# A change to a kernel

A Trainium2 kernel in Tile. Each change is traced through the code before it is run; then its result is given, and at the end why.

## The inputs

From the reference program:

~~~python
D_MODEL = 1024
BATCH = 1
SEQ = 512
DEPTH = 2
GRID_W = 64
CTX_LEN = 256
Q_BLOCK = 128
EPS = 1e-6
ROPE_THETA = 10000.0
DA_HEADS = 4
DA_QK_DIM = 64
DA_V_DIM = 2 * DA_QK_DIM
DA_WIDTH = DA_HEADS * DA_V_DIM
GQ_HEADS = 8
GQ_KV_HEADS = 2
GQ_GROUP = GQ_HEADS // GQ_KV_HEADS
GQ_DIM = 128
GQ_WIDTH = GQ_HEADS * GQ_DIM
HY_WIDTH = 512
HY_ORDER = 2
HY_SHORT = 3
HY_EMB = 33
HY_BANDS = (HY_EMB - 1) // 2
HY_FFN = 64
HY_TARGET = 1e-2
HY_FAST_PCT = 0.3
HY_SLOW_PCT = 1.5
HY_MAX_DECAY = math.log(HY_TARGET) / HY_FAST_PCT
HY_MIN_DECAY = math.log(HY_TARGET) / HY_SLOW_PCT
HY_U = (HY_ORDER + 1) * HY_WIDTH
D_MIX = DA_WIDTH + GQ_WIDTH + HY_WIDTH
COL_SIZES = (DA_HEADS * 2 * DA_QK_DIM, DA_HEADS * 2 * DA_QK_DIM, DA_WIDTH, DA_WIDTH,
             GQ_WIDTH, GQ_KV_HEADS * GQ_DIM, GQ_KV_HEADS * GQ_DIM, GQ_WIDTH,
             HY_U, HY_WIDTH)
D_IN = sum(COL_SIZES)
kernel_name = 'hymba_style_diffattn_gqa_hyena_dit'
_drawn_inputs = setup_inputs
def setup_inputs(seed: int = 0) -> dict:
    key = jax.random.key(seed)
    ks = jax.random.split(key, 27)
    f32 = jnp.float32
    def nrm(k, shape, s):
        return s * jax.random.normal(k, shape, f32)
    def gain(k, shape):
        return 1.0 + 0.02 * jax.random.normal(k, shape, f32)
    D = D_MODEL
    return {
        'x': nrm(ks[0], (BATCH, SEQ, D), 1.0),
        'c': nrm(ks[1], (BATCH, D), 1.0),
        'ctx': nrm(ks[2], (BATCH, CTX_LEN, D), 1.0),
        'c_ctx': nrm(ks[3], (D,), 1.0),
        'ada_w': nrm(ks[4], (DEPTH, D, 3 * D), D ** -0.5),
        'ada_b': nrm(ks[5], (DEPTH, 3 * D), 0.01),
        'norm_g': gain(ks[6], (DEPTH, D)),
        'w_in': nrm(ks[7], (DEPTH, D, D_IN), D ** -0.5),
        'w_out': nrm(ks[8], (DEPTH, D_MIX, D), D_MIX ** -0.5),
        'da_lambda': nrm(ks[9], (DEPTH, 4, DA_QK_DIM), 0.1),
        'da_subln_g': gain(ks[10], (DEPTH, DA_V_DIM)),
        'gq_q_g': gain(ks[11], (DEPTH, GQ_DIM)),
        'gq_k_g': gain(ks[12], (DEPTH, GQ_DIM)),
        'gq_out_g': gain(ks[13], (DEPTH, GQ_WIDTH)),
        'hy_short_w': nrm(ks[14], (DEPTH, HY_SHORT, HY_U), HY_SHORT ** -0.5),
        'hy_short_b': nrm(ks[15], (DEPTH, HY_U), 0.01),
        'hy_w1': nrm(ks[16], (DEPTH, HY_EMB, HY_FFN), HY_EMB ** -0.5),
        'hy_b1': nrm(ks[17], (DEPTH, HY_FFN), 0.1),
        'hy_w2': nrm(ks[18], (DEPTH, HY_FFN, HY_FFN), HY_FFN ** -0.5),
        'hy_b2': nrm(ks[19], (DEPTH, HY_FFN), 0.1),
        'hy_w3': nrm(ks[20], (DEPTH, HY_FFN, HY_FFN), HY_FFN ** -0.5),
        'hy_b3': nrm(ks[21], (DEPTH, HY_FFN), 0.1),
        'hy_w4': nrm(ks[22], (DEPTH, HY_FFN, 2 * HY_WIDTH), HY_FFN ** -0.5),
        'hy_freq': gain(ks[23], (DEPTH, HY_FFN)),
        'hy_bias': nrm(ks[24], (DEPTH, HY_WIDTH), 1.0),
        'hy_out_g': gain(ks[25], (DEPTH, HY_WIDTH)),
        'final_g': gain(ks[26], (D,)),
    }
def setup_inputs(seed=0):
    import zlib
    import numpy as np
    out = dict(_drawn_inputs(seed))
    spreads = {}
    factors = {'ada_b': 3.191,
     'norm_g': 3.629,
     'da_lambda': 5.247,
     'da_subln_g': 8.0,
     'gq_q_g': 8.0,
     'gq_k_g': 8.0,
     'gq_out_g': 6.063,
     'hy_short_b': 8.0,
     'hy_freq': 7.374,
     'hy_out_g': 8.0,
     'final_g': 2.787}
    for name, (base, spread) in spreads.items():
        noise = np.random.default_rng([zlib.crc32(name.encode()), seed]).standard_normal(out[name].shape)
        drawn = base * np.exp(spread * noise) if base else spread * noise
        out[name] = __import__('jax').numpy.asarray(drawn.astype(out[name].dtype))
    for name, factor in factors.items():
        out[name] = (out[name] * factor).astype(out[name].dtype)
    return out
~~~

## The kernel

This version passes the check below. Parts that the changes do not touch are left out, as marked.

~~~python
import math
from collections import deque
from contextlib import ExitStack
import numpy as np
import concourse.bass as bass
import concourse.tile as tile
from concourse import mybir
from concourse._compat import with_exitstack
F32 = mybir.dt.float32
F32R = mybir.dt.float32r
AF = mybir.ActivationFunctionType
ALU = mybir.AluOpType
# ... lines 13 to 17 left out
L, LC, D = 512, 256, 1024
# ... lines 19 to 23 left out
GQ_C = [dict(kv=9 * 0 + 5 * g, q=[5 * g + 1, 5 * g + 3], gate=[5 * g + 2, 5 * g + 4]) for g in range(2)]
DA_C = [dict(v=10 + 4 * p, qk=[11 + 4 * p, 12 + 4 * p], gate=13 + 4 * p) for p in range(2)]
HY_C = [dict(xv=18 + 2 * b, xg=19 + 2 * b) for b in range(4)]
C_SUBLN, C_GQO, C_HYO, C_SW, C_SB, C_SKIP, C_NG, C_N = 0, 1, 9, 13, 49, 61, 65, 73
class Background:
# ... lines 29 to 31 left out
    def add(self, gen):
        self.queue.append(gen)
# ... lines 34 to 52 left out
def hybrid_mixer(ctx: ExitStack, tc: tile.TileContext, a, out):
    nc = tc.nc
    ACT, DVE, POOL, PE, SP = nc.scalar, nc.vector, nc.gpsimd, nc.tensor, nc.sync
    cp = ctx.enter_context(tc.tile_pool(name="cp", bufs=1))
    hp = ctx.enter_context(tc.tile_pool(name="hp", bufs=12))
    up = ctx.enter_context(tc.tile_pool(name="up", bufs=20))
    dt = ctx.enter_context(tc.tile_pool(name="dt", bufs=2))
    wp = ctx.enter_context(tc.tile_pool(name="wp", bufs=8))
    rp = ctx.enter_context(tc.tile_pool(name="rp", bufs=2))
    pa = ctx.enter_context(tc.tile_pool(name="pa", bufs=6))
    pt = ctx.enter_context(tc.tile_pool(name="pt", bufs=5))
    tp = ctx.enter_context(tc.tile_pool(name="tp", bufs=5))
    ta = ctx.enter_context(tc.tile_pool(name="ta", bufs=5))
# ... lines 66 to 70 left out
    pS = ctx.enter_context(tc.tile_pool(name="pS", bufs=2, space=PSUM))
    pT = ctx.enter_context(tc.tile_pool(name="pT", bufs=1, space=PSUM))
    pO = ctx.enter_context(tc.tile_pool(name="pO", bufs=1, space=PSUM))
    dr = ctx.enter_context(tc.tile_pool(name="dr", bufs=1, space=DRAM))
    x1d = dr.tile([L, D], F32, tag="x1d", name="x1d")
    c1d = dr.tile([LC, D], F32, tag="c1d", name="c1d")
    yx = [[dr.tile([128, 2, L] if b < 8 else [128, L], F32, tag=f"yx{l}_{b}", name=f"yx{l}_{b}") for b in range(16)]
          for l in range(2)]
    yc = [dr.tile([128, LC], F32, tag=f"yc_{b}", name=f"yc_{b}") for b in range(8, 16)]
    yc = [dr.tile([128, 2, 2, LC], F32, tag=f"yg_{b}", name=f"yg_{b}") for b in range(4)] * 2 + yc
    gd = [dr.tile([128, 768], F32, tag=f"gd{i}", name=f"gd{i}") for i in range(24)]
    gated = [dr.tile([2, D], F32, tag=f"gt{l}", name=f"gt{l}") for l in range(2)]
# ... lines 83 to 96 left out
    for l in range(2):
        t = cp.tile([128, C_N], F32, tag=f"cols{l}", name=f"cols{l}")
        SP.dma_start(t, a["cols"][l])
        cols.append(t)
# ... lines 101 to 118 left out
    def split(pool, tag, src, hi_eng="act", lo_eng="pool", shape=None):
        shape = shape or list(src.shape)
        hi = pool.tile(shape, F32R, tag=tag, name=tag + "h")
        lo = pool.tile(shape, F32R, tag=tag, name=tag + "l")
        if hi_eng == "act":
            ACT.activation(hi, src, AF.Copy)
        else:
            DVE.tensor_copy(hi, src)
        e = POOL if lo_eng == "pool" else DVE
        e.tensor_tensor(out=lo, in0=src, in1=hi.bitcast(F32), op=ALU.subtract)
        return hi, lo
    def table(src):
        t = dt.tile([128] + list(src.shape[1:]), F32R, tag="dt", name="tab")
        POOL.dma_start(t, src)
# ... lines 133 to 135 left out
        DVE.tensor_scalar(out=m, in0=ms, scalar1=scale, scalar2=EPS, op0=ALU.mult, op1=ALU.add)
# ... lines 137 to 140 left out
        DVE.tensor_tensor(out=t, in0=r, in1=r, op=ALU.mult)
        DVE.tensor_tensor(out=t, in0=t, in1=m, op=ALU.mult)
        DVE.tensor_scalar(out=t, in0=t, scalar1=-0.5, scalar2=1.5, op0=ALU.mult, op1=ALU.add)
        r2 = small(n)
        DVE.tensor_tensor(out=r2, in0=r, in1=t, op=ALU.mult)
        return r2
    def sigmoid_into(dst, src):
        ACT.activation(dst, src, AF.Abs)
        ACT.activation(dst, dst, AF.Exp, scale=-1.0)
        ACT.activation(dst, dst, AF.Ln, bias=onec[:dst.shape[0]])
        DVE.scalar_tensor_tensor(out=dst, in0=src, scalar=0.0, in1=dst, op0=ALU.min, op1=ALU.subtract)
# ... lines 152 to 154 left out
    def filter_loads():
        zt = []
        for n in (512, 256):
            z = up.tile([33, n], F32, tag="u", name="zt")
            SP.dma_start(z, a[f"z{n}"])
            zt.append(z)
        ws = []
        for i in range(3):
            w = ta.tile([128, 64] if i else [33, 2, 64], F32, tag="ta", name="wf")
            SP.dma_start(w, a[f"hy_w{i + 1}"])
            ws.append(w)
# ... lines 166 to 168 left out
    def filter_mlps(zt, ws, bc, after):
# ... lines 170 to 173 left out
        for i in range(3):
            w = ws[i]
            hn, sins = [], []
            for sp in range(2):
# ... lines 178 to 186 left out
                v = up.tile([128, n], F32, tag="u", name="v")
                m = up.tile([128, n], F32, tag="u", name="m")
# ... lines 189 to 195 left out
                o = up.tile([128, n], F32, tag="u", name="hmlp")
                with tc.issue_after(after):
                    sins.append(ACT.activation(o[r], v[r], AF.Sin))
                hn.append(o)
            h = hn
        return h, sins
    def filter_gen(l, key, n, h, w4):
# ... lines 203 to 207 left out
        for p in range(2):
# ... lines 209 to 213 left out
            for tt in range(nt * p, nt * p + nt):
                dcs.append(pt.tile([128, 512], F32, tag="pt", name="dc"))
# ... lines 216 to 220 left out
            eps = [pS.tile([128, 2, 512], F32, tag="S", name="EOf") for _ in range(nkb)]
            for t in range(nt):
# ... lines 223 to 225 left out
                for j, ps in enumerate((pf, pb)):
                    PE.matmul(ps, h[n == 256][r, tt * 128:(tt + 1) * 128], w4[j][r], start=True, stop=True)
                dc = dcs[t]
                fw = up.tile([128, 512], F32, tag="u", name="fw")
# ... lines 230 to 232 left out
                bw = up.tile([128, 512], F32, tag="u", name="bw")
# ... lines 234 to 238 left out
                if tt == 0:
                    POOL.tensor_tensor(out=acc, in0=q1, in1=q2, op=ALU.add)
                else:
                    POOL.tensor_tensor(out=q1, in0=q1, in1=q2, op=ALU.add)
                    POOL.tensor_tensor(out=acc, in0=acc, in1=q1, op=ALU.add)
                s = pt.tile([128, 512], F32, tag="pt", name="s")
                POOL.tensor_tensor(out=s, in0=fw, in1=bw, op=ALU.add)
                DVE.tensor_tensor(out=fw, in0=fw, in1=bw, op=ALU.subtract)
                sd = [split(up, "u", s, "act", "dve"), split(up, "u", fw, "act", "dve")]
# ... lines 248 to 257 left out
            for kb in range(nkb):
                for f in range(2):
                    if p == 0:
                        e = up.tile([128, 512], F32, tag="u", name="Ef")
                        ACT.activation(e, eps[kb][:, f], AF.Copy)
                        ev[kb, f] = e
                    else:
# ... lines 265 to 268 left out
                        DVE.tensor_tensor(out=e, in0=e, in1=eps[kb][:, f], op=ALU.subtract)
# ... lines 270 to 279 left out
    def silu_c():
# ... lines 281 to 285 left out
        POOL.memset(cs, 0.0)
        DVE.tensor_tensor(out=cs[:, :, 0:2], in0=ct.rearrange("p (k i) -> p k i", i=2),
                          in1=sg.rearrange("p (k i) -> p k i", i=2), op=ALU.mult)
        return cs, last
    def mod_start(l, cols_):
        t = cp.tile([128, 512], F32, tag="mrow", name="mrow")
        POOL.memset(t, 0.0)
# ... lines 293 to 308 left out
        DVE.tensor_tensor(out=rows, in0=ps, in1=rows, op=ALU.add)
# ... lines 310 to 323 left out
    def mod_load(ks, src):
        tiles = []
        for h, k in enumerate(ks):
# ... lines 327 to 329 left out
            tiles.append(w)
        return tiles
    def mod_add(rows, ks, cs, tiles):
        ps = pO.tile([128, 512], F32, tag="O", name="psm")
        for h, k in enumerate(ks):
# ... lines 335 to 338 left out
        DVE.tensor_tensor(out=rows, in0=ps, in1=rows, op=ALU.add)
    def mod_gen(cs):
# ... lines 341 to 344 left out
        tiles = mod_load(work[0][2], src[False][0])
        yield
        for i, (l, cols_, ks) in enumerate(work):
# ... lines 348 to 355 left out
            elif ks[1] == 7:
# ... lines 357 to 359 left out
                for j in range(2):
                    SP.dma_start(gated[l][:, j * 512:(j + 1) * 512], g[32 * j:32 * j + 2])
            yield
    def gain_tables(l):
        tabs = {}
        craw = tp.tile([128, 4, 64], F32, tag="tp", name="craw")
        SP.dma_start(craw, a["cosG"])
        sraw = tp.tile([128, 4, 64], F32, tag="tp", name="sraw")
        SP.dma_start(sraw, a["sinG"])
        for nm, sc in (("q", 128 ** -0.5), ("k", 1.0)):
            g = lt.tile([128, 128], F32, tag=f"g{nm}", name=f"g{nm}")
            SP.dma_start(g, a[f"g{nm}"][l:l + 1].partition_broadcast(128).rearrange("p o d -> p (o d)"))
# ... lines 372 to 383 left out
    def split2(src, shape):
        t = hp.tile([128, 2] + shape, F32R, tag="h", name="hT")
        DVE.tensor_copy(t[:, 0], src)
        DVE.tensor_tensor(out=t[:, 1], in0=src, in1=t[:, 0].bitcast(F32), op=ALU.subtract)
        return t[:, 0], t[:, 1]
    def make_hT_x(xq, A, B):
        res = []
        for k in range(8):
# ... lines 392 to 394 left out
            h = tp.tile([128, 512], F32, tag="tp", name="hf")
            ACT.activation(h, ps, AF.Identity, bias=B[:, k, 0:1], scale=A[:, k, 0:1])
            res.append(split2(h, [512]))
        return res
    def make_hT_c(cq, A, B):
        res = []
        for kp in range(4):
# ... lines 402 to 407 left out
            h = tp.tile([128, 2, 256], F32, tag="tp", name="hf")
# ... lines 409 to 411 left out
            hi, lo = split2(h, [2, 256])
            res += [(hi[:, 0], lo[:, 0]), (hi[:, 1], lo[:, 1])]
# ... lines 414 to 416 left out
        DVE.tensor_reduce(out=r, in_=s[:, :t * n].rearrange("p (t q) -> p t q", q=n), axis=AX.X, op=ALU.add)
# ... lines 418 to 420 left out
    def load_x0(xd):
        xq = []
        sx = sm.tile([128, 16], F32, tag="sm", name="sx")
        for q in range(4):
            t = pa.tile([128, 4, 256], F32, tag="pa", name="xq")
# ... lines 426 to 429 left out
            else:
                sq = wp.tile([128, 4, 256], F32, tag="w", name="sq0")
                POOL.tensor_tensor(out=sq, in0=t, in1=t, op=ALU.mult)
                DVE.tensor_reduce(out=sx[:, q::4], in_=sq, axis=AX.X, op=ALU.add)
            xq.append(t)
        return xq, row_sums(sx, 4, 4)
    def scale_x(xq, ss, n):
        r = rsqrt_cols(ss, n, 1.0 / D)
        for q, x in enumerate(xq):
            e = DVE if q % 2 else POOL
            e.tensor_tensor(out=x, in0=x, in1=r.unsqueeze(2).to_broadcast(list(x.shape)), op=ALU.mult)
    def load_c0(cd):
        cq = []
        sc = sm.tile([128, 16], F32, tag="sm", name="sc")
        for q in range(2):
            t = pa.tile([128, 2, 512], F32, tag="pa", name="cq")
# ... lines 446 to 448 left out
            cq.append(t)
        scale_x(cq, row_sums(sc, 2, 2), 2)
        return cq
    def wload(src):
        raw = rp.tile([128, 4, 256], F32, tag="raw", name="raw")
        SP.dma_start(raw, src)
        return split(wp, "w", raw, "act", "pool")
    def wchunk(l, ch):
        return [wload(a["w_in"][l, ch, :, 4 * j:4 * j + 4]) for j in range(2)]
    def layer(l, hx, hc, tabs, late):
        full = l == 0
# ... lines 460 to 463 left out
        def proj_tok(W, pair):
# ... lines 465 to 467 left out
            for i in range(2):
                for k in range(8):
                    Wh, Wl = W[k // 4]
# ... lines 471 to 473 left out
        def proj_feat(W, mb, isx):
# ... lines 475 to 479 left out
            for k in range(8):
                Wh, Wl = W[k // 4]
# ... lines 482 to 484 left out
        def gates(W, b0):
            for mb in range(2):
                for isx in ([True, False] if full else [True]):
                    n = L if isx else LC
                    ps = proj_feat(W, mb, isx)
                    t = tp.tile([128, n], F32, tag="tp", name="sg")
# ... lines 491 to 493 left out
        def evac_split(dh, dl, ps):
            ACT.activation(dh, ps, AF.Copy)
            return DVE.tensor_tensor(out=dl, in0=ps, in1=dh.bitcast(F32), op=ALU.subtract)
        def norm_rope(ps, H, pair, tab):
            g, C, S = tab
            v = ps.rearrange("p t (h d) -> p t h d", d=128)
            t1 = tp.tile([128, 2, H, 128], F32, tag="tp", name="t1")
            sq = tp.tile([128, 2, H, 128], F32, tag="tp", name="sq")
            ACT.activation(sq, v, AF.Square)
# ... lines 503 to 506 left out
            else:
                t2 = tp.tile([128, 2, H, 128], F32, tag="tp", name="t2")
# ... lines 509 to 516 left out
                POOL.tensor_tensor(out=t1, in0=t1, in1=t2, op=ALU.add)
            ss = small(2 * H)
            DVE.tensor_reduce(out=ss, in_=sq.rearrange("p t h d -> p (t h) d"), axis=AX.X, op=ALU.add)
# ... lines 520 to 524 left out
        nq, ng = (7, 4) if full else (4, 2)
        qpairs = [0, 1, 2] if full else [0, 1]
        def softmax_scores(qstat, keys, klist):
            n = 256 * len(klist)
            S = pS.tile([128, 1024], F32, tag="S", name="S")
            for i, kp in enumerate(klist):
                ops = keys(kp)
                for j, (w, m) in enumerate([(qstat[si], mo) for si, mo in ops]):
# ... lines 533 to 535 left out
            P = pa.tile([128, 768], F32, tag="pa", name="P")
# ... lines 537 to 541 left out
        def pv(aa, klist, vget):
            O = pO.tile([128, 256], F32, tag="O", name="O")
            for i, kp in enumerate(klist):
# ... lines 545 to 558 left out
        def yslice(j, b):
            return yx[l][b][:, j * 256:(j + 1) * 256] if j < 2 else yc[b][:, :]
# ... lines 561 to 564 left out
        def token_rms(acc, width):
            nt = 6 if full else 4
# ... lines 567 to 580 left out
        def hyena_xv(b):
            sides = [True, False] if full else [True]
            if full and b % 2 == 0:
                hu[b // 2] = up.tile([128, 2, 256], F32, tag="u", name="uc")
            W = wchunk(l, HY_C[b]["xv"])
            for isx in sides:
                n = L if isx else LC
                t = []
                for mb in range(2):
                    ps = proj_feat(W, mb, isx)
                    c = tp.tile([128, n], F32, tag="tp", name="cv")
                    conv(ps, n, 4 + 4 * mb + b, c)
                    t.append(c)
                u = up.tile([128, 512], F32, tag="u", name="ux") if isx else hu[b // 2][:, b % 2]
                hu[b, isx] = u
                POOL.tensor_tensor(out=u, in0=t[0], in1=t[1], op=ALU.mult)
                SP.dma_start(hyd[4 * l + b][isx]["u"], u)
        def hyena_xg(b):
            W = wchunk(l, HY_C[b]["xg"])
            for isx in [True, False] if full else [True]:
                n = L if isx else LC
                ps = proj_feat(W, 0, isx)
                t = tp.tile([128, n], F32, tag="tp", name="cx")
                conv(ps, n, b, t)
                SP.dma_start(hyd[4 * l + b][isx]["x"], t)
                ps = proj_feat(W, 1, isx)
                t = tp.tile([128, n], F32, tag="tp", name="sgt")
# ... lines 608 to 610 left out
        def hyena_chain(hf):
            u = {(bb, s): hu[2 * hf + bb, s] for bb in range(2) for s in ([True, False] if full else [True])}
            def uT_tiles(isx):
                hv = 2 if isx else 1
                res = []
                for p in range(2):
                    T = pT.tile([128, hv, 256], F32, tag="T", name="uT")
                    for hh in range(hv):
                        for bb in range(2):
                            PE.transpose(T[:, hh, bb * 128:(bb + 1) * 128],
                                         u[bb, isx][:, 256 * hh + p:256 * hh + 256:2], ident)
                    h = up.tile([128, hv, 256], F32R, tag="u", name="uTh")
                    lo = up.tile([128, hv, 256], F32R, tag="u", name="uTl")
                    evac_split(h, lo, T)
                    res.append((h, lo))
                return res
            def spectral(EO, sp):
                Es = pt.tile([128, 2, 256], F32, tag="pt", name="Es")
                ACT.activation(Es, EO[:, 0], AF.Copy)
                UW = pa.tile([128, 2, 2, 256], F32, tag="pa", name="UW")
                H = pa.tile([128, 4, 256], F32, tag="pa", name="H")
                SP.dma_start(H, sp[:, :, hf * 256:(hf + 1) * 256])
                for i in range(2):
                    X = UW[:, i]
                    DVE.tensor_tensor(out=X, in0=Es, in1=EO[:, 1], op=ALU.subtract if i else ALU.add)
                    m2 = pt.tile([128, 2, 256], F32, tag="pt", name="m2")
                    POOL.tensor_tensor(out=m2, in0=X, in1=H[:, 2 * i + 1:2 * i + 2].to_broadcast([128, 2, 256]),
                                       op=ALU.mult)
                    DVE.tensor_tensor(out=X, in0=X, in1=H[:, 2 * i:2 * i + 1].to_broadcast([128, 2, 256]), op=ALU.mult)
                    DVE.tensor_tensor(out=X[:, 0], in0=X[:, 0], in1=m2[:, 1], op=ALU.subtract)
                    DVE.tensor_tensor(out=X[:, 1], in0=X[:, 1], in1=m2[:, 0], op=ALU.add)
                return UW[:, 0], UW[:, 1]
            def zsplit(src, lo_eng):
                z = pa.tile([128, 2, 2, 256], F32R, tag="pa", name="Z")
                ACT.activation(z[:, 0], src, AF.Copy)
                lo_eng.tensor_tensor(out=z[:, 1], in0=src, in1=z[:, 0].bitcast(F32), op=ALU.subtract)
                return z[:, 0], z[:, 1]
            def finish(ps, b, bb, isx):
# ... lines 649 to 655 left out
                POOL.tensor_tensor(out=us, in0=us, in1=col(l, C_SKIP + b).to_broadcast([128, n]), op=ALU.mult)
# ... lines 657 to 669 left out
                else:
                    sq = pt.tile([128, n], F32, tag="pt", name="sq")
                    ACT.activation(sq, o, AF.Square)
                    POOL.tensor_tensor(out=asl, in0=asl, in1=sq, op=ALU.add)
# ... lines 674 to 676 left out
                SP.dma_start(yx[l][12 + b][:, :] if isx else yc[12 + b][:, :], y)
# ... lines 678 to 680 left out
            for kb in range(2):
                EO = pS.tile([128, 2, 2, 256], F32, tag="S", name="EO")
# ... lines 683 to 690 left out
                for p in range(2):
                    z = pt.tile([128, 2, 256], F32, tag="pt", name="z")
                    DVE.tensor_tensor(out=z, in0=Y, in1=Yp, op=ALU.subtract if p else ALU.add)
                    Z[kb, p] = zsplit(z, POOL if p else DVE)
                yield
            yps = pS.tile([128, 2, 2, 256], F32, tag="S", name="yps")
            for p in range(2):
                tb = [table(a["inv512"][p, f]) for f in range(2)]
                for bb in range(2):
                    for kb in range(2):
                        for f in range(2):
                            zh, zl = Z[kb, p]
                            th, tl = tb[f]
                            mm3(yps[:, bb, p], zh[:, f, bb * 128:(bb + 1) * 128], zl[:, f, bb * 128:(bb + 1) * 128],
                                th[:, kb], tl[:, kb], kb == 0 and f == 0, kb == 1 and f == 1)
                yield
            for bb in range(2):
                finish(yps[:, bb], 2 * hf + bb, bb, True)
                yield
            if full:
# ... lines 711 to 713 left out
                EO = pS.tile([128, 2, 2, 256], F32, tag="S", name="EO")
# ... lines 715 to 722 left out
                yps = pS.tile([128, 2, 2, 256], F32, tag="S", name="yps")
                for bb in range(2):
                    for i in range(2):
                        for f in range(2):
                            mm3(yps[:, bb, 0], Z[i][0][:, f, bb * 128:(bb + 1) * 128], Z[i][1][:, f, bb * 128:(bb + 1) * 128],
                                tb[i][0][:, f], tb[i][1][:, f], i == 0 and f == 0, i == 1 and f == 1)
                yield
                for bb in range(2):
                    finish(yps[:, bb, 0], 2 * hf + bb, bb, False)
# ... lines 732 to 735 left out
        for hf in range(2):
# ... lines 737 to 739 left out
            if hf == 0 and full:
# ... lines 741 to 743 left out
                hyena_xg(1)
        hyena_xg(2)
        hyena_xg(3)
        accG = rr.tile([128, 768], F32, tag="rr", name="accG")
        def gq_att(g, c, kT, V, qT):
            for j in qpairs:
                for hh in range(2):
                    head = 4 * g + 2 * c + hh
                    if j != 1:
                        slow.tick()
                    kl_ = klist_of(j)
                    gt = gate_tile(head, j)
                    aa = []
                    for i in range(2):
                        qs = [qT[j][0][:, hh, i * 128:(i + 1) * 128], qT[j][1][:, hh, i * 128:(i + 1) * 128]]
                        P, rs, n = softmax_scores(
                            qs, lambda kp: [(0, kT[kp][0]), (0, kT[kp][1]), (1, kT[kp][0])], kl_)
                        if i:
                            DVE.tensor_scalar(out=P[:, :n], in0=P[:, :n], scalar1=rs, scalar2=None, op0=ALU.mult)
                        else:
                            POOL.tensor_tensor(out=P[:, :n], in0=P[:, :n], in1=rs.to_broadcast([128, n]),
                                               op=ALU.mult)
                        aa.append(P)
                    O = pv(aa, kl_, lambda kp, kk: (V[kp][0][:, kk], V[kp][1][:, kk]))
                    asl = accG[:, j * 256:(j + 1) * 256]
                    if head == 0:
                        ACT.activation(asl, O, AF.Square)
                    else:
                        sq = ta.tile([128, 256], F32, tag="ta", name="sq")
                        ACT.activation(sq, O, AF.Square)
                        POOL.tensor_tensor(out=asl, in0=asl, in1=sq, op=ALU.add)
                    y = ta.tile([128, 256], F32, tag="ta", name="y")
                    DVE.scalar_tensor_tensor(out=y, in0=O, scalar=col(l, C_GQO + head), in1=gt,
                                             op0=ALU.mult, op1=ALU.mult)
                    yp = split(ta, "ta", y)
                    for i in range(2):
                        dst = yx[l][head][:, i, j * 256:(j + 1) * 256] if j < 2 else yc[head // 2][:, i, head % 2]
                        SP.dma_start(dst, yp[i].bitcast(F32))
                    yield
            if g == 1 and c == 1:
                rms["G"] = token_rms(accG, 1024)
        for g in range(2):
            W = wchunk(l, GQ_C[g]["kv"])
            kT, V = {}, {}
            for p in pairs:
                ps = proj_tok(W, p)
                vv = up.tile([128, 2, 2, 128], F32R, tag="u", name="vv")
                vh, vl = vv[:, 0], vv[:, 1]
                evac_split(vh, vl, ps[:, :, 128:256])
                V[p] = (vh, vl)
                kr = norm_rope(ps[:, :, 0:128], 1, p, tabs["k"])
                T = ps.rearrange("p t d -> p (t d)")[:, 0:256]
                for t in range(2):
                    PE.transpose(T[:, t * 128:(t + 1) * 128], kr[:, t], ident)
                kk = up.tile([128, 2, 256], F32R, tag="u", name="kk")
                kh, kl = kk[:, 0], kk[:, 1]
                evac_split(kh, kl, T)
                kT[p] = (kh, kl)
            for c in range(2):
                W = wchunk(l, GQ_C[g]["q"][c])
                qT = {}
                for p in qpairs:
                    ps = proj_tok(W, p)
                    qr = norm_rope(ps, 2, p, tabs["q"])
                    T = ps
                    for h in range(2):
                        for t in range(2):
                            PE.transpose(T[:, h, t * 128:(t + 1) * 128], qr[:, 2 * t + h], ident)
                    qh = up.tile([128, 2, 256], F32R, tag="u", name="qh")
                    ql = up.tile([128, 2, 256], F32R, tag="u", name="ql")
                    evac_split(qh, ql, T)
                    qT[p] = (qh, ql)
                W = wchunk(l, GQ_C[g]["gate"][c])
                gates(W, 4 * g + 2 * c)
                if g == 0 and c == 0:
                    bg.drain()
                    for gen in late[1:]:
# ... lines 821 to 827 stand in the diff
                kl_ = klist_of(j)
                gt = gate_tile(8 + head, j)
                aa = []
                for i in range(2):
                    PP = []
                    for c in range(2):
                        PP.append(softmax_scores(
                            [qs[j][:, c, i * 128:(i + 1) * 128]],
                            lambda kp: [(0, kH[kp][:, c]), (0, kL[kp][:, c])], kl_))
                    (P0, r0, n), (P1, r1, _) = PP
                    rl = stat1()
                    DVE.tensor_tensor(out=rl, in0=r1, in1=neg_lam[l], op=ALU.mult)
                    ACT.activation(P1[:, :n], P1[:, :n], AF.Copy, scale=rl)
                    DVE.scalar_tensor_tensor(out=P0[:, :n], in0=P0[:, :n], scalar=r0, in1=P1[:, :n],
                                             op0=ALU.mult, op1=ALU.add)
                    aa.append(P0)
                O = pv(aa, kl_, lambda kp, kk: (V[kp][0][:, kk, hh * 128:(hh + 1) * 128],
                                                V[kp][1][:, kk, hh * 128:(hh + 1) * 128]))
                sq = ta.tile([128, 256], F32, tag="ta", name="sq")
                ACT.activation(sq, O, AF.Square)
                y = ta.tile([128, 256], F32, tag="ta", name="y")
                DVE.scalar_tensor_tensor(out=y, in0=O, scalar=subln[l], in1=gt,
                                         op0=ALU.mult, op1=ALU.mult)
                ms = pO.tile([128, 256], F32, tag="O", name="ms")
# ... lines 852 to 859 stand in the diff
            V = {}
            for p in pairs:
                ps = proj_tok(W, p)
                vh = up.tile([128, 2, 256], F32R, tag="u", name="vh")
                vl = up.tile([128, 2, 256], F32R, tag="u", name="vl")
                evac_split(vh, vl, ps)
                V[p] = (vh, vl)
            if pr == 0:
                gates(wchunk(l, DA_C[0]["gate"]), 8)
            for hh in range(2):
                head = 2 * pr + hh
                if head == 1:
                    gates(wchunk(l, DA_C[1]["gate"]), 10)
                W = wchunk(l, DA_C[pr]["qk"][hh])
                qs, kH, kL = {}, {}, {}
                for p in (0, 1):
                    ps = proj_tok(W, p)
                    qd = [tp.tile([128, 4, 2, 64], F32, tag="tp", name="qd") for _ in range(2)]
                    v = ps.rearrange("p t (c d) -> p t c d", d=64)
                    t1 = tp.tile([128, 2, 4, 64], F32, tag="tp", name="t1")
                    t2 = tp.tile([128, 2, 4, 64], F32, tag="tp", name="t2")
                    cb = cosD[:, 2 * p:2 * p + 2].unsqueeze(2).to_broadcast([128, 2, 4, 32])
                    sb = sinD[:, 2 * p:2 * p + 2].unsqueeze(2).to_broadcast([128, 2, 4, 32])
                    for h in range(2):
                        d, s = slice(32 * h, 32 * h + 32), slice(32 - 32 * h, 64 - 32 * h)
                        DVE.tensor_tensor(out=t1[:, :, :, d], in0=v[:, :, :, d], in1=cb, op=ALU.mult)
                        DVE.tensor_tensor(out=t2[:, :, :, d], in0=v[:, :, :, s], in1=sb, op=ALU.mult)
                    for t in range(2):
                        for h in range(2):
                            d = slice(32 * h, 32 * h + 32)
                            e = DVE if t else POOL
                            e.tensor_tensor(out=qd[t][:, :, :, d],
                                            in0=t1[:, t, :, d].unsqueeze(2).to_broadcast([128, 4, 2, 32]),
                                            in1=t2[:, t, :, d].unsqueeze(2).to_broadcast([128, 4, 2, 32]),
                                            op=ALU.add if h else ALU.subtract)
                    for qk in range(2):
                        T = ps
                        for c in range(2):
                            for t in range(2):
                                PE.transpose(T[:, c, t * 128:(t + 1) * 128],
                                             qd[t][:, 2 * qk + c].rearrange("p a d -> p (a d)"), ident)
                        if qk == 0:
                            st = up.tile([128, 2, 256], F32R, tag="u", name="qs")
                            ACT.activation(st, T, AF.Copy, scale=0.125)
                            DVE.scalar_tensor_tensor(out=st[64:128], in0=T[64:128], scalar=0.125,
                                                     in1=st[64:128].bitcast(F32), op0=ALU.mult, op1=ALU.subtract)
                            qs[p] = st
                        else:
                            kh = up.tile([128, 2, 256], F32R, tag="u", name="kH")
                            kl = up.tile([128, 2, 256], F32R, tag="u", name="kL")
                            evac_split(kh, kl, T)
                            kH[p], kL[p] = kh, kl
                if full:
                    ps = proj_feat(W, 0, False)
                    st = up.tile([128, 2, 256], F32R, tag="u", name="qs")
                    ACT.activation(st[0:64, 0], ps[0:64], AF.Copy, scale=0.125)
                    ACT.activation(st[0:64, 1], ps[64:128], AF.Copy, scale=0.125)
                    ACT.activation(st[64:128, 1], ps[64:128], AF.Copy, scale=0.125)
                    for c in range(2):
                        r = slice(64 * c, 64 * c + 64)
                        DVE.scalar_tensor_tensor(out=st[64:128, c], in0=ps[r], scalar=0.125,
                                                 in1=st[r, c].bitcast(F32), op0=ALU.mult, op1=ALU.subtract)
                    qs[2] = st
                ps = proj_feat(W, 1, False)
                kh = up.tile([128, 2, 256], F32R, tag="u", name="kH")
                kl = up.tile([128, 2, 256], F32R, tag="u", name="kL")
                for c in range(2):
                    r = slice(64 * c, 64 * c + 64)
                    for d in (c, 1 - c):
                        ACT.activation(kh[64 * d:64 * d + 64, c], ps[r], AF.Copy)
                    for d in (1 - c, c):
                        DVE.tensor_tensor(out=kl[64 * d:64 * d + 64, c], in0=ps[r], in1=kh[r, c].bitcast(F32),
                                          op=ALU.subtract)
                kH[2], kL[2] = kh, kl
                att.add(da_att(head, hh, V, qs, kH, kL))
                att.spread(len(qpairs), {0: nq, 1: 3 + nq - ng, 2: nq - ng, 3: 1}[head])
# ... lines 936 to 942 stand in the diff
                t = hp.tile([128, 2] + shape, F32R, tag="h", name="yT")
            elif i < 14:
                t = dt.tile([128, 2] + shape, F32R, tag="dt", name="yT")
            else:
                t = None
            h, lo = (t[:, 0], t[:, 1]) if t is not None else [up.tile([128] + shape, F32R, tag="u", name="yT")
                                                             for _ in range(2)]
            ACT.activation(h, src, AF.Copy)
            (POOL if i < 12 else DVE).tensor_tensor(out=lo, in0=src, in1=h.bitcast(F32), op=ALU.subtract)
            return h, lo
        ny = 0
        for b in order[:8]:
            t = hp.tile([128, 2, 512], F32R, tag="h", name="yT")
            POOL.dma_start(t, yx[l][b][:, :, :])
            yt[b, True] = (t[:, 0], t[:, 1])
            ny += 1
            if full and b % 2 == 1:
                t = hp.tile([128, 2, 2, 256], F32R, tag="h", name="yT")
                POOL.dma_start(t, yc[b // 2][:, :, :, :])
# ... lines 962 to 991 stand in the diff
                    v = pS.tile([128, 4, 256], F32, tag="S", name="px")
                    acc = [v[:, slot[i]] for i in range(n)]
                stop = {}
                for first in range(0, n, 2):
                    for j in js:
                        for i in range(first, min(first + 2, n)):
                            t = ts[i]
                            tk = t if t < 4 else t - 4
                            for kk in range(4):
                                yh, yl = yt[order[4 * j + kk], t < 4]
                                st = j == js[0] and kk == 0
                                ins = mm3(acc[i], yh[:, tk * 128:(tk + 1) * 128], yl[:, tk * 128:(tk + 1) * 128],
                                          W[j][0][:, kk], W[j][1][:, kk], st, j == js[-1] and kk == 3)
                                if st and i >= 2:
                                    in_order(ins[0], stop[i - 2])
# ... lines 1007 to 1017 stand in the diff
                        DVE.scalar_tensor_tensor(out=pms[i], in0=acc[i], scalar=rH[:, t:t + 1], in1=pms[i],
# ... lines 1019 to 1025 stand in the diff
                DVE.tensor_tensor(out=pm, in0=pm, in1=gr[:, t // 4], op=ALU.mult)
# ... lines 1027 to 1038 stand in the diff
                    ct = pa.tile([128, 2, 512], F32, tag="pa", name="cq")
                    SP.dma_start(ct, a["ctx"][:, q * 256:(q + 2) * 256].rearrange("(t p) n -> p t n", p=128))
                    cq.append(ct)
                cv = cq[-1][:, :, (q % 2) * 256:(q % 2) * 256 + 256]
            xq.append(xt)
            if full:
# ... lines 1045 to 1058 stand in the diff
        return xq, sx
    cs, last = silu_c()
    mlp = filter_loads()
    h = []
    w4 = []
    f0 = filter_gen(0, "0x", 512, h, w4)
    for j in range(2):
        w = up.tile([128, 512], F32, tag="u", name="w4")
        SP.dma_start(w, a["hy_w4"][:, j * 512:(j + 1) * 512])
        w4.append(w)
    next(f0)
    xq, ssx = load_x0(a["x"])
    hl, sins = filter_mlps(*mlp, last.ins)
    h += hl
    rows = mod_rows0(cs)
    with tc.issue_after(sins[0].ins), tc.issue_after(sins[1].ins):
        pre = ACT.preload_act_table_set(ACT_SET)
    ctx.enter_context(tc.issue_after(pre.ins))
    scale_x(xq, ssx, 4)
    next(f0)
    next(f0)
    mods = [mod_finish(0, rows, pj, "pj"), None]
    hx = make_hT_x(xq, *mods[0])
    cq = load_c0(a["ctx"])
    hc = make_hT_c(cq, *mods[0])
    neg_lam = []
    subln = []
    for l in range(2):
        lam_init = 0.8 - 0.6 * math.exp(-0.3 * l)
        lb = tp.tile([128, 4, 64], F32, tag="tp", name="lb")
        SP.dma_start(lb, a["da_lambda"][l].partition_broadcast(128))
        pr = tp.tile([128, 2, 64], F32, tag="tp", name="pr")
        lv = lb.rearrange("p (a b) d -> p a b d", b=2)
        DVE.tensor_tensor(out=pr, in0=lv[:, :, 0, :], in1=lv[:, :, 1, :], op=ALU.mult)
        s2 = small(2)
        DVE.tensor_reduce(out=s2, in_=pr, axis=AX.X, op=ALU.add)
        ACT.activation(s2, s2, AF.Exp)
        nl = cp.tile([128, 1], F32, tag=f"nl{l}", name=f"nl{l}")
        DVE.tensor_tensor(out=nl, in0=s2[:, 1:2], in1=s2[:, 0:1], op=ALU.subtract)
        DVE.tensor_scalar(out=nl, in0=nl, scalar1=-lam_init, scalar2=None, op0=ALU.add)
        neg_lam.append(nl)
        sg = cp.tile([128, 1], F32, tag=f"sl{l}", name=f"sl{l}")
        DVE.tensor_scalar(out=sg, in0=col(l, C_SUBLN), scalar1=1.0 - lam_init, scalar2=None, op0=ALU.mult)
        subln.append(sg)
    cosD = cp.tile([128, 4, 32], F32, tag="cosD", name="cosD")
    SP.dma_start(cosD, a["cosD"])
    sinD = cp.tile([128, 4, 32], F32, tag="sinD", name="sinD")
    SP.dma_start(sinD, a["sinD"])
    bg.add(f0)
    bg.add(filter_gen(0, "0c", 256, h, w4))
    late = [filter_gen(1, "1x", 512, h, w4), mod_gen(cs)]
    hx, hc = layer(0, hx, hc, gain_tables(0), late)
    xq, sx = layer(1, hx, hc, gain_tables(1), [])
    fg = pa.tile([128, 1024], F32, tag="pa", name="fg")
    SP.dma_start(fg, a["final_g"].partition_broadcast(128).rearrange("p o d -> p (o d)"))
    for t in range(4):
        ss = small(1)
        DVE.tensor_reduce(out=ss, in_=sx[:, 4 * t:4 * t + 4], axis=AX.X, op=ALU.add)
        r = rsqrt_cols(ss, 1, 1.0 / D)
        for q in range(4):
            DVE.scalar_tensor_tensor(out=xq[q][:, t], in0=xq[q][:, t], scalar=r,
                                     in1=fg[:, q * 256:(q + 1) * 256], op0=ALU.mult, op1=ALU.mult)
            SP.dma_start(out[t * 128:(t + 1) * 128, q * 256:(q + 1) * 256], xq[q][:, t])
def _constants():
    c = {}
    def hl(t):
        def rnd(v):
            b = v.astype(np.float32).view(np.uint32).astype(np.uint64)
            return ((b + 0x800) & 0xFFFFF000).astype(np.uint32).view(np.float32)
        hi = rnd(t)
        return np.stack([hi, rnd(t - hi)], -2)
    c["ident"] = np.eye(128, dtype=np.float32)
    def axial(hd):
        rows_n = L // 64
        row = np.repeat(np.arange(rows_n), 64).astype(np.float32)
        colv = np.tile(np.arange(64), rows_n).astype(np.float32)
        ad = hd // 2
        inv = (10000.0 ** (-np.arange(0, ad, 2, dtype=np.float32) / np.float32(ad))).astype(np.float32)
# ... lines 1137 to 1141 left out
    for n in (512, 256):
        order = np.concatenate([np.arange(0, n, 2), np.arange(1, n, 2)])
# ... lines 1144 to 1147 left out
        c[f"z{n}"] = np.ascontiguousarray(z[order].T)
        dl = np.linspace(math.log(1e-2) / 1.5, math.log(1e-2) / 0.3, 512, dtype=np.float32)
        dec = np.exp(-t * np.abs(dl)[None]).astype(np.float32)[order]
# ... lines 1151 to 1190 left out
def _layout(v):
# ... lines 1192 to 1200 left out
    order = []
    for g in range(2):
        order.append(np.concatenate([KG + 128 * g + pg, VG + 128 * g + ar(128)]))
        for c in range(2):
            h0 = 4 * g + 2 * c
            order.append(np.concatenate([QG + 128 * (h0 + i) + pg for i in range(2)]))
            order.append(GG + 128 * h0 + ar(256))
    for p in range(2):
        order.append(VA + 256 * p + ar(256))
        for h in range(2):
            hd = 2 * p + h
            order.append(np.concatenate([QA + 128 * hd + pd, QA + 128 * hd + 64 + pd,
                                         KA + 128 * hd + pd, KA + 128 * hd + 64 + pd]))
        order.append(GA + 256 * p + ar(256))
    for b in range(4):
        order.append(np.concatenate([UH + 512 + 128 * b + ar(128), UH + 1024 + 128 * b + ar(128)]))
        order.append(np.concatenate([UH + 128 * b + ar(128), GH + 128 * b + ar(128)]))
    w = np.stack([v["w_in"][:, :, o] for o in order], 1)
    A["w_in"] = w.reshape(2, NCHUNK, 8, 128, 256).transpose(0, 1, 3, 2, 4)
    wo = v["w_out"].reshape(2, 16, 128, 4, 256)
    perm = list(range(4, 12)) + list(range(12, 16)) + list(range(0, 4))
    A["w_out"] = wo[:, perm].transpose(0, 3, 2, 1, 4)
# ... lines 1223 to 1234 left out
def kernel(**inputs):
# ... lines 1236 to 1240 left out
    args = {k[3:]: nc.dram_tensor(k, t.shape, mybir.dt.from_np(t.dtype), kind="ExternalInput").ap()
# ... lines 1242 to 1247 left out
~~~

## The check

Each version is built for the chip and then run in the instruction-level simulator with its race detector on. The run must end, and the outputs must be finite and agree with the reference within bounds. A version can fail by a data race, a semaphore race, a deadlock, NaN or inf, wrong values, a read of memory that it has not written, or a refusal by the build. The simulator fills memory that was never written with NaN and refuses most reads of bytes that still belong to an earlier tile. Tile gives a tile its slot at its first write; tiles of one tag take their slots in the order in which the code first writes them, while other ready work may be reordered; a deadlock over slots is found when the kernel is built.

## Change 1, to the kernel above

~~~diff
--- before.py
+++ after.py
@@ -821,7 +821,13 @@
                         slow.add(gen)
                 att.add(gq_att(g, c, kT, V, qT))
                 att.spread(2 * len(qpairs), nq + (0 if c == 0 else 3 if g == 0 else 1))
+        yt = {}
         def da_att(head, hh, V, qs, kH, kL):
+            if head == 3:
+                yt[11, True] = [up.tile([128, 512], F32R, tag="u", name="yT") for _ in range(2)]
+                if full:
+                    t = up.tile([128, 2, 256], F32R, tag="u", name="yT")
+                    yt[11, False] = (t[:, 0], t[:, 1])
             for j in qpairs:
                 if j != 1:
                     slow.tick()
@@ -852,8 +858,16 @@
                 PE.matmul(ms, ones, sq, start=True, stop=True)
                 ACT.activation(sq, ms, AF.Ln, scale=1.0 / 128, bias=epst)
                 ACT.activation(sq, sq, AF.Exp, scale=-0.5)
-                POOL.tensor_tensor(out=y, in0=y, in1=sq, op=ALU.mult)
-                SP.dma_start(yslice(j, 8 + head), y)
+                if head < 3:
+                    POOL.tensor_tensor(out=y, in0=y, in1=sq, op=ALU.mult)
+                    SP.dma_start(yslice(j, 8 + head), y)
+                else:
+                    DVE.tensor_tensor(out=y, in0=y, in1=sq, op=ALU.mult)
+                    h, lo = yt[11, j < 2]
+                    if j < 2:
+                        h, lo = h[:, j * 256:(j + 1) * 256], lo[:, j * 256:(j + 1) * 256]
+                    ACT.activation(h, y, AF.Copy)
+                    DVE.tensor_tensor(out=lo, in0=y, in1=h.bitcast(F32), op=ALU.subtract)
                 yield
         for pr in range(2):
             W = wchunk(l, DA_C[pr]["v"])
@@ -936,7 +950,6 @@
         att.drain()
         slow.drain()
         rG, rH = rms["G"], rms["H"]
-        yt = {}
         order = list(range(0, 8)) + list(range(12, 16)) + list(range(8, 12))
         def ysplit(i, n, src, shape):
             if i < 12:
@@ -962,30 +975,31 @@
                 for i in range(2):
                     yt[b - 1 + i, False] = (t[:, 0, i], t[:, 1, i])
                 ny += 1
-        for b in order[8:]:
+        for b in order[8:15]:
             t = tp.tile([128, 512], F32, tag="tp", name="yld")
             SP.dma_start(t, yx[l][b][:, :])
             yt[b, True] = ysplit(ny, 512, t, [512])
             ny += 1
-            if full and b % 2 == 1:
-                t = tp.tile([128, 2, 256], F32, tag="tp", name="ycld")
-                for i in range(2):
-                    SP.dma_start(t[:, i], yc[b - 1 + i][:, :])
-                h, lo = ysplit(ny, 512, t, [2, 256])
+            if full and (b % 2 == 1 or b == 10):
+                bs = [b] if b == 10 else [b - 1, b]
+                t = tp.tile([128, len(bs), 256], F32, tag="tp", name="ycld")
+                for i, bb in enumerate(bs):
+                    SP.dma_start(t[:, i], yc[bb][:, :])
+                h, lo = ysplit(ny, 512, t, [len(bs), 256])
                 ny += 1
-                for i in range(2):
-                    yt[b - 1 + i, False] = (h[:, i], lo[:, i])
+                for i, bb in enumerate(bs):
+                    yt[bb, False] = (h[:, i], lo[:, i])
         xsrc = a["x"] if l == 0 else x1d
         xq, cq = [], []
         sx = sm.tile([128, 16], F32, tag="sm", name="sx")
         scs = sm.tile([128, 16], F32, tag="sm", name="scs") if full else None
         last = l == 1
-        def wo_group(W, ts, early):
+        def wo_part(W, ts, pms, brs, q):
             n = len(ts)
-            pms = []
             slot = [0, 2, 1, 3]
-            for br, js in enumerate(((0, 1), (2,), (3,))):
-                if early and br < 2:
+            for br in brs:
+                js = ((0, 1), (2,), (3,))[br]
+                if q == 0 and br < 2:
                     v = [pj.tile([128, 2, 256], F32, tag="pj", name="px") for _ in range(2)]
                     acc = [v[i % 2][:, i // 2] for i in range(n)]
                 else:
@@ -1007,11 +1021,11 @@
                                 stop[i] = ins[1]
                 for i, t in enumerate(ts):
                     if br == 0:
-                        if early and i % 3 == 0:
+                        if q == 0 and i % 3 == 0:
                             v = rr.tile([128, 3, 256], F32, tag="rr", name="pm")
-                        elif not early and i % 2 == 0:
+                        elif q > 0 and i % 2 == 0:
                             v = pt.tile([128, 2, 256], F32, tag="pt", name="pm")
-                        pm = v[:, i % (3 if early else 2)]
+                        pm = v[:, i % (2 if q else 3)]
                         pms.append(pm)
                         ACT.activation(pm, acc[i], AF.Copy, scale=rG[:, t:t + 1])
                     elif br == 1:
@@ -1019,7 +1033,6 @@
                                                  op0=ALU.mult, op1=ALU.add)
                     else:
                         DVE.tensor_tensor(out=pms[i], in0=acc[i], in1=pms[i], op=ALU.add)
-            return pms
         def residual(ts, pms, xt, cv, gr, q):
             for t, pm in zip(ts, pms):
                 dst = xt[:, t] if t < 4 else cv[:, t - 4]
@@ -1027,12 +1040,12 @@
                 POOL.tensor_tensor(out=dst, in0=dst, in1=pm, op=ALU.add)
                 ac = sx[:, 4 * t + q:4 * t + q + 1] if t < 4 else scs[:, 4 * (t - 4) + q:4 * (t - 4) + q + 1]
                 sumsq(ac, dst, ta.tile([128, 256], F32, tag="ta", name="sqj"))
-        for q in range(4):
-            W = [wload(a["w_out"][l, q, :, 4 * i:4 * i + 4]) for i in range(4)]
+        def wo_load(q, i):
+            return wload(a["w_out"][l, q, :, 4 * i:4 * i + 4])
+        def wo_start(q):
+            W = [wo_load(q, i) for i in range(3)]
             xt = pa.tile([128, 4, 256], F32, tag="pa", name="xq")
             SP.dma_start(xt, xsrc[:, q * 256:(q + 1) * 256].rearrange("(t p) n -> p t n", p=128))
-            gr = tp.tile([128, 2, 256], F32, tag="tp", name="gr")
-            SP.dma_start(gr, gated[l][:, q * 256:(q + 1) * 256].partition_broadcast(128))
             cv = None
             if full:
                 if q % 2 == 0:
@@ -1045,14 +1058,36 @@
                 plan = ((0, 2, 4), (1, 3, 5)) if q < 3 else ((0, 1, 2, 3), (4, 5))
             else:
                 plan = ((0, 1, 2, 3),) if q < 3 else ((0, 1, 2), (3,))
-            for gi, ts in enumerate(plan):
-                pms = wo_group(W, ts, q == 0)
+            return W, xt, cv, [(ts, []) for ts in plan]
+        def wo_finish(q, W, xt, cv, plan, brs):
+            nonlocal hx_next
+            gr = tp.tile([128, 2, 256], F32, tag="tp", name="gr")
+            SP.dma_start(gr, gated[l][:, q * 256:(q + 1) * 256].partition_broadcast(128))
+            for gi, (ts, pms) in enumerate(plan):
+                wo_part(W, ts, pms, brs, q)
                 residual(ts, pms, xt, cv, gr, q)
                 if not last and gi == len(plan) - 1 - (q == 3):
                     SP.dma_start(x1d[:, q * 256:(q + 1) * 256].rearrange("(t p) n -> p t n", p=128), xt)
                 if gi == 0 and full and q == 3:
                     scale_x(xq, row_sums(sx, 4, 4), 4)
                     hx_next = make_hT_x(xq, *mods[1])
+        hx_next = None
+        early = []
+        for q in range(2):
+            W, xt, cv, plan = wo_start(q)
+            if q == 0:
+                W.append(wo_load(q, 3))
+            for ts, pms in plan:
+                wo_part(W, ts, pms, (0, 1), q)
+            early.append((W, xt, cv, plan))
+        for q in range(4):
+            if q < 2:
+                W, xt, cv, plan = early[q]
+            else:
+                W, xt, cv, plan = wo_start(q)
+            if q > 0:
+                W.append(wo_load(q, 3))
+            wo_finish(q, W, xt, cv, plan, (2,) if q < 2 else (0, 1, 2))
         if full:
             scale_x(cq, row_sums(scs, 2, 4), 2)
             return hx_next, make_hT_c(cq, *mods[1])
~~~

### Trace

1. The diff, hunk by hunk.
- `yt = {}` moves above `da_att`. At head 3 that generator makes two `up` tiles `[128, 512]` (tag `u`) and, if `full`, a third, `[128, 2, 256]`.
- Head 3 no longer stores `y` to `yslice(j, 11)`. It multiplies on DVE and writes `h` (ACT) and `lo` (DVE) into those tiles.
- The load loop runs over `order[8:15]`. The context pair (10, 11) becomes a single load for b = 10.
- `wo_group` becomes `wo_part(W, ts, pms, brs, q)`, which takes branches from outside.
- The q loop splits into `wo_start` and `wo_finish`. For q = 0 and 1, branches 0 and 1 run early. The fourth weight load is delayed, and `gr` moves into `wo_finish`. Tags touched: `w`, `raw`, `pa`, `tp`, `pt`, `rr`, `pj`, `S`.

2. Head 3's new writes. In layer 0 `qpairs = [0, 1, 2]`.
- For j = 0, `h` is columns 0:256 of the first tile. For j = 1 it is columns 256:512. For j = 2, `yt[11, False]` gives `t[:, 0]` and `t[:, 1]`, each `[128, 256]`.
- `y` is `[128, 256]`, so shapes match. All operands are SBUF and start at partition 0. `h.bitcast(F32)` is read by DVE after ACT writes it, and Tile tracks that dependency.
- ACT and DVE may write F32R here exactly as `split` declares it. Every byte of the three tiles is written before the projection reads it.
- In layer 1, `qpairs = [0, 1]` covers all 512 columns of both tiles, and no context tile is made.
- Nothing is wrong in this step.

3. Does any reader still use the dropped store? `order = 0..7, 12..15, 8..11`, so `order[8:15]` is 12, 13, 14, 15, 8, 9, 10. Block 11 is never loaded. For context, b = 13, 15 and 9 take pairs, and b = 10 takes `bs = [10]` with shape `[1, 256]`. `yc[11]` is not read either. All of `yt[0..11, True/False]` and `yt[12..15]` get entries. Closed.

4. How many `up` slots do the converted blocks need in layer 0? `up` has `bufs=20`, and all these tiles share tag `u`.
- The first loop over `order[:8]` adds 8 token tiles, plus one context tile for each odd b (1, 3, 5, 7). That makes 12 `hp` tiles, and `ny` = 12 afterwards. `hp` has 12 slots.
- In `ysplit`, `i < 12` uses `hp`, `i < 14` uses `dt` (2 slots), and any other i takes two `up` tiles.

Walking the new loop by `ny`: 12 is block 12 and 13 is block 13 (both in `dt`). 14 is context 12/13, 15 is block 14, 16 is block 15, 17 is context 14/15, 18 is block 8, 19 is block 9, 20 is context 8/9, 21 is block 10, 22 is context 10.
- Indices 14 to 22 are nine items, so 18 `up` tiles.
- Step 2 adds three: two token tiles and one context tile for block 11.
- Total: 21 tiles against 20 slots.

5. Cross-check of that count on the passing code. The old loop ran `ny` 12 to 23 (eight token items and four context pairs). Two went to `dt` and ten to `up`, which is 20 tiles, exactly `bufs=20`. The change removes one token item from the loop (two tiles) and keeps four context items, while block 11 brings three tiles back. The net is plus one, because context 10 alone costs two tiles just as the pair did.

6. Can any of the first 20 be released before the 21st is written? The block-11 tiles are first written in `da_att`, before `att.drain()` and the loop. The 21st in write order is therefore the `lo` of item 22, `yt[10, False]`.
- A slot comes free after a tile's last access. Each `yt[b, True]` is read in `wo_part` for every q through q = 3, in the group `(0, 1, 2, 3)`. Each `yt[b, False]` is read for t = 4 and 5, last in q = 3's group `(4, 5)`.
- So no `yT` tile is free until q = 3's matmuls have run.

7. Could q = 3's matmuls run without item 22? `wo_finish(0, ..., (2,))` has `js = (3,)`, which is `order[12..15]` = 8, 9, 10, 11. Its first group is `(0, 2, 4)`. For t = 4, kk = 2 it reads `yt[10, False]`, both `yh` and `yl`.
- Its accumulator is a `pS` tile, tag `S`, `bufs=2`. `S` tiles are first written in code order.
- The early part of q = 1 uses `pS` for branches 0 and 1. Those tiles need only blocks in `order[:12]`, so they can finish.
- Then come q = 0's two branch-2 groups, `(0, 2, 4)` and `(1, 3, 5)`. Each includes a context tile row (t = 4, t = 5) that needs `yt[10, False]`, so neither accumulator can finish. They occupy both `S` slots.
- Every later `S` tile, q = 3's included, waits behind them. Moving other ready work forward does not help, since q = 3 accumulates only in `pS` (`if q == 0 and br < 2` selects `pj`).

The cycle is: `lo` of item 22 waits for an `up` slot; the slot waits for q = 3's matmuls; those wait for `S`; `S` waits for q = 0's branch 2; that waits for `lo` of item 22.

8. Could some other use of tag `u` lend a slot? Other `up` tiles (V, `qs`, `kH`, `kL`, `hmlp`, filter tiles) only occupy slots earlier, and freeing all of them leaves 20. The 21 `yT` tiles alone exceed that. The cycle holds on every schedule.

9. Layer 1: `ny` starts at 8 after the first loop, so the seven items are 8 to 14. Four go to `hp`, two to `dt`, one to `up` (two tiles), plus block 11's two, four in all. No trouble there, though layer 0 comes first.

10. Weights in `wp` (8 slots, two per load). q = 0 takes 8. The early part finishes with loads 0 to 2, freeing 6, while load 3 stays for `wo_finish(0)`. q = 1 takes three loads, exactly 6. Its fourth comes after its early part has freed slots. This closes with no slot to spare.

11. Held partials. q = 1 keeps groups of three, giving tiles at i = 0 and 2, so four `pt` tiles of 5. q = 0 keeps two `rr` tiles at once; the `rr` buffer count is in omitted lines. `pa` holds at most four `xq` and two `cq`, which is 6 of 6.

12. Names: `hx_next = None` is assigned in `layer` before `wo_finish` is called, so `nonlocal` resolves. `pms` lists come from `plan` and persist from the early part to `wo_finish`. Closed.

13. Weighing. The operands, indices and weight slots hold. The certain fault is tag `u` in layer 0: 21 tiles simultaneously live over 20 slots, with the release depending on the tile that cannot be placed. Tile looks for slot deadlocks while building, so the forecast is a deadlock found when the kernel is built, ahead of any simulated value.

Verdict before the run: it deadlocks (chance of passing: 3 in 100).

### Result

The version deadlocked.

~~~text
DeadlockException: Deadlock detected!
Tile tab_12036 (needed by I-12037, InstDMACopy from kernel.py::132) is waiting for a slot of tag 'dt' of pool 'dt' (bufs=2); all of that tag's slots are held by yT_10101, yT_10106.
Tile H_12112 (needed by I-12113, InstDMACopy from kernel.py::632) is waiting for a slot of tag 'pa' of pool 'pa' (bufs=6); all of that tag's slots are held by cq_10188, cq_10930, xq_10186, xq_10452, xq_10928, xq_11299.
Tile yT_10163 (needed by I-10165, InstTensorTensor from kernel.py::964) is waiting for a slot of tag 'u' of pool 'up' (bufs=20); all of that tag's slots are held by yT_10112, yT_10113, yT_10118, yT_10119, yT_10124, yT_10125, yT_10131, yT_10132, yT_10137, yT_10138, yT_10143, yT_10144, yT_10150, yT_10151, yT_10156, yT_10157, yT_10162, yT_9749, yT_9750, yT_9751.
Tile wh_10924 (needed by I-10926, InstActivation from kernel.py::124) is waiting for a slot of tag 'w' of pool 'wp' (bufs=8); all of that tag's slots are held by wh_10192, wh_10799, wh_10912, wh_10918, wl_10193, wl_10800, wl_10913, wl_10919.
Tile raw_11281 (needed by I-11282, InstDMACopy from kernel.py::454) is waiting for a slot of tag 'raw' (without tag= or offset=, a tile's tag is its name) of pool 'rp' (bufs=2); all of that tag's slots are held by raw_10922, raw_10932.
Tile px_10805 (needed by I-10806, InstMatmult from kernel.py::112) is waiting for a slot of tag 'S' of pool 'pS' (bufs=2); all of that tag's slots are held by px_10692, px_10744.
If the tiles on a line above must be live at the same time, raise bufs= for their tag or give some of them another tag.
  line 1279, in kernel: with tile.TileContext(nc, schedule_with_timeline_sim=True) as tc:
~~~

## Trying a fix

Steps 4 to 7 found this fault. The `up` line is their count: twenty `yT` tiles, 9749 to 9751 from `da_att`, hold tag `u`, and yT_10163 is the `lo` of item 22. px_10692 and px_10744 are the two `S` accumulators of step 7.

~~~diff
--- before.py
+++ after.py
@@ -957,4 +957,6 @@
             elif i < 14:
                 t = dt.tile([128, 2] + shape, F32R, tag="dt", name="yT")
+            elif shape[0] == 1:
+                t = up.tile([128, 2] + shape, F32R, tag="u", name="yT")
             else:
                 t = None
~~~

Only context block 10 has `shape[0] == 1`; its halves fill one 2 KiB `u` tile, so layer 0 needs 20 of 20 slots. Q = 0's branch 2 can then finish and release `S` and `w`, and later `pa` and `dt`. The `wp` and `pa` counts stay full but close in code order, and `pt` holds four of five. The remaining risk is a hidden fault in left-out lines such as `in_order` or `sumsq`. Chance of passing: 87 in 100.

The patched version passed the check.

The patched version passed, so twenty `u` slots suffice and nothing behind them was blocked for another reason; it was not run on a chip. The patch cures the fault for the check and keeps the whole change. It gives up separate slots for the two halves of context 10, which are now freed together, and leaves no `u` slot spare. No printed line repeats the slip. The risk seen in the left-out `in_order` and `sumsq` did not come true.

## Why change 1 failed

The rule comes from the code and the message: tiles that are live together must not outnumber their tag's slots when no slot can come free before the last of them is written. Before change 1 the same `ysplit` used exactly `bufs=20` slots of tag `u` in layer 0, since context 10 and 11 shared one pair of tiles.

On a chip. The build stops while the instructions are being ordered, so no program exists and nothing reaches a chip.

The trace in hindsight. Steps 4, 6 and 7 decided the verdict, and what it takes from them holds.

Step 6's "before `att.drain()`" rests on left-out lines of `Background`, and it is likely off: after `att.add` for head 3 only `att.spread` stands before the drain, so the three tiles are likely written inside the drain. The cycle needs only that the three tiles come before the loop. Step 11 left the `rr` count open, and no `rr` line appears in the message. The patched version settles the `wp`, `pt`, `pa` and `rr` counts of steps 10 and 11 as sufficient. The trace named no second fault, and the run showed none.

To carry over. When a change moves some tiles of a full tag to an earlier producer and splits a shared pair, recount every tile of that tag live until its last reader against `bufs`; half-size leftovers such as context 10 alone still cost whole slots.
